# A change to a kernel

A Trainium2 kernel in raw Bass. Each change is traced through the code before it is run; then its result is given, and at the end why.

## The inputs

From the reference program:

~~~python
D_MODEL = 1024
BATCH = 1
SEQ = 1024
DEPTH = 1
DEC_BATCH = 8
DEC_SEQ = 1
PAST_LEN = 2048
PAGE_SIZE = 128
HEAD_DIM = 64
N_HEADS_SB = 8
SB_WIDTH = N_HEADS_SB * HEAD_DIM
SB_BLOCK = 128
SB_BIAS_INIT = -6.0
DIL_CONFIGS = ((128, 1), (512, 4), (2048, 16))
N_DIL_GROUPS = len(DIL_CONFIGS)
HEADS_PER_GROUP = 4
DIL_GROUP_WIDTH = HEADS_PER_GROUP * HEAD_DIM
DIL_WIDTH = N_DIL_GROUPS * DIL_GROUP_WIDTH
IN_SPLITS = (SB_WIDTH,) * 3 + (DIL_WIDTH,) * 3 + (D_MODEL,) * 2
IN_WIDTH = sum(IN_SPLITS)
ROPE_THETA = 10000.0
RMS_EPS = 1e-6
N_EXPERTS = 64
N_EXPERT_GROUPS = 8
TOPK_GROUPS = 4
TOP_K = 8
D_EXPERT = 256
D_SHARED = 256
ROUTED_SCALE = 2.5
MOE_BLOCK_PROMPT = 128
MOE_BLOCK_SAMPLE = 8
kernel_name = 'hybrid_stickbreak_dilated_moe_step'
F32 = jnp.float32
_drawn_inputs = setup_inputs
def setup_inputs(seed: int = 0) -> dict:
    key = jax.random.key(seed)
    ks = iter(jax.random.split(key, 32))
    def nrm(shape, scale=1.0):
        return jax.random.normal(next(ks), shape, jnp.float32) * scale
    def gain(shape):
        return 1.0 + nrm(shape, 0.02)
    n_pages = PAST_LEN // PAGE_SIZE
    n_used = DEC_BATCH * n_pages
    n_pool = n_used + max(1, n_used // 4)
    inp = {}
    inp['x_prompt'] = nrm((BATCH, SEQ, D_MODEL))
    inp['x_sample'] = nrm((DEC_BATCH, DEC_SEQ, D_MODEL))
    inp['cache_sb_kv'] = nrm((DEPTH, n_pool, PAGE_SIZE, 2, N_HEADS_SB, HEAD_DIM))
    inp['page_table'] = jax.random.permutation(next(ks), n_pool)[:n_used].reshape(DEC_BATCH, n_pages).astype(jnp.int32)
    for g, (win, _) in enumerate(DIL_CONFIGS):
        inp['cache_win%d_kv' % g] = nrm((DEPTH, DEC_BATCH, min(win, PAST_LEN), 2, HEADS_PER_GROUP, HEAD_DIM))
    inp['norm1_g'] = gain((DEPTH, D_MODEL))
    inp['w_in'] = nrm((DEPTH, D_MODEL, IN_WIDTH), D_MODEL ** -0.5)
    inp['qn_g'] = gain((DEPTH, HEAD_DIM))
    inp['kn_g'] = gain((DEPTH, HEAD_DIM))
    inp['sb_bias'] = SB_BIAS_INIT + nrm((DEPTH, N_HEADS_SB), 0.1)
    inp['w_br_a'] = nrm((DEPTH, SB_WIDTH, D_MODEL), SB_WIDTH ** -0.5)
    inp['w_br_b'] = nrm((DEPTH, DIL_GROUP_WIDTH, D_MODEL), DIL_GROUP_WIDTH ** -0.5)
    inp['w_out'] = nrm((DEPTH, D_MODEL, D_MODEL), D_MODEL ** -0.5)
    inp['norm2_g'] = gain((DEPTH, D_MODEL))
    inp['w_router'] = nrm((DEPTH, D_MODEL, N_EXPERTS), D_MODEL ** -0.5)
    inp['router_bias'] = nrm((DEPTH, N_EXPERTS), 0.01)
    inp['w_e_gate'] = nrm((DEPTH, N_EXPERTS, D_MODEL, D_EXPERT), D_MODEL ** -0.5)
    inp['w_e_up'] = nrm((DEPTH, N_EXPERTS, D_MODEL, D_EXPERT), D_MODEL ** -0.5)
    inp['w_e_down'] = nrm((DEPTH, N_EXPERTS, D_EXPERT, D_MODEL), D_EXPERT ** -0.5)
    inp['w_s_gate'] = nrm((DEPTH, D_MODEL, D_SHARED), D_MODEL ** -0.5)
    inp['w_s_up'] = nrm((DEPTH, D_MODEL, D_SHARED), D_MODEL ** -0.5)
    inp['w_s_down'] = nrm((DEPTH, D_SHARED, D_MODEL), D_SHARED ** -0.5)
    return inp
def setup_inputs(seed=0):
    import zlib
    import numpy as np
    out = dict(_drawn_inputs(seed))
    spreads = {}
    factors = {'qn_g': 3.554, 'kn_g': 3.178}
    for name, (base, spread) in spreads.items():
        noise = np.random.default_rng([zlib.crc32(name.encode()), seed]).standard_normal(out[name].shape)
        drawn = base * np.exp(spread * noise) if base else spread * noise
        out[name] = __import__('jax').numpy.asarray(drawn.astype(out[name].dtype))
    for name, factor in factors.items():
        out[name] = (out[name] * factor).astype(out[name].dtype)
    return out
~~~

## The kernel

This version passes the check below. Parts that the changes do not touch are left out, as marked.

~~~python
import math
from contextlib import ExitStack
import numpy as np
import concourse.bass as bass
from concourse import mybir
ALU = mybir.AluOpType
ACT = mybir.ActivationFunctionType
F32 = mybir.dt.float32
F32R = mybir.dt.float32r
I32 = mybir.dt.int32
AX_X = mybir.AxisListType.X
P = 128
D = 1024
S = 1024
NS = 8
T = S + NS
NT = S // P + 1
# ... lines 18 to 35 left out
DE = 256
BLK = 160
QT = 4
TAIL = BLK - P
UNITS = BLK // TAIL
# ... lines 41 to 46 left out
GATE_H0 = KC * S + SBW
GATE_W0 = GATE_H0 + KC * S + SBW
# ... lines 49 to 84 left out
STEP = [min(d, S // P) for d in DIL]
def by_residue(ap, g):
    return ap.rearrange("p (r l) -> p r l", r=STEP[g])
def build(nc, a, o):
# ... lines 89 to 93 left out
    scratch = dict(
        ht=dram("ht_scratch", [P, KC * T]),
        samp=dram("samp_scratch", [NS, 3 * SBW + 3 * DW]),
        dv=dram("dv_scratch", [S, DW]),
# ... lines 98 to 106 left out
    with ExitStack() as ctx:
# ... lines 108 to 117 left out
        with ExitStack() as attention:
            turned = attention.enter_context(nc.sbuf_tensor("turned", [P, 20, S], F32))
# ... lines 120 to 131 left out
def phase_project(nc, a, o, sc, ident, turned):
# ... lines 133 to 154 left out
    with ExitStack() as ctx:
# ... lines 156 to 187 left out
        pH = ctx.enter_context(nc.psum_tensor("pH", [P, D], F32))
# ... lines 189 to 206 left out
        hT_psum = sem("hT_psum")
# ... lines 208 to 243 left out
        def stores(i):
# ... lines 245 to 252 left out
            if n >= 3:
                for half in range(items[i]["w"] // GW):
# ... lines 255 to 262 left out
                    w0 = r0 - (S - min(WIN[g], S))
# ... lines 264 to 268 left out
        with nc.Block() as block:
# ... lines 270 to 348 left out
            def _(act):
# ... lines 350 to 369 left out
                def take_hT(t):
                    m = rows_of(t)
                    act.wait_ge(hT_psum, t + 1)
# ... lines 373 to 375 left out
                    act.activation(rawT(t), pH[:, :].rearrange("p (c t) -> p c t", t=P)[:, :, :m], ACT.Copy).then_inc(raw_ready, 1)
# ... lines 377 to 439 left out
            def _(dve):
# ... lines 441 to 445 left out
                def scale_x(t):
# ... lines 447 to 450 left out
                    if t >= 2:
                        dve.wait_ge(hT_psum, t - 1)
# ... lines 453 to 529 left out
            def _(pe):
                def turn_h(t):
# ... lines 532 to 536 left out
                    for c in range(KC):
                        last = pe.transpose(pH[:, c * P:c * P + m], hv[:, c, :], ident[:m, :m])
                    last.then_inc(hT_psum, 1)
# ... lines 540 to 586 left out
def phase_stick(nc, a, o, sc, ident, turned, oT, odT):
# ... lines 588 to 591 left out
    for hp in range(SBH // 2):
        for c in range(S // QC):
# ... lines 594 to 611 left out
    M0 = S // P // 2
# ... lines 613 to 623 left out
    with ExitStack() as ctx:
        sb = lambda name, shape, dt=F32: ctx.enter_context(nc.sbuf_tensor(name, shape, dt))
        sem = sc["semaphore"]
        v = sb("v_rows", [P, S // P, SBW])
# ... lines 628 to 630 left out
        before = sb("before", [P, P])
# ... lines 632 to 704 left out
        with nc.Block() as block:
# ... lines 706 to 736 left out
            def _(dve):
# ... lines 738 to 834 left out
                dve.tensor_copy(oT[:, :, S:T], s_cols).then_inc(s_out_copied, 1)
# ... lines 836 to 948 left out
            def _(pe):
# ... lines 950 to 952 left out
                for i in range(-1, TICKS):
                    j = i - 3
                    if 0 <= j < NI:
# ... lines 956 to 962 left out
                        n = it["hp"] * (S // QC) + it["c"]
# ... lines 964 to 1036 left out
def phase_windows(nc, a, o, sc, ident, turned, odT):
    HALF = S // P // 2
# ... lines 1039 to 1069 left out
    with ExitStack() as ctx:
# ... lines 1071 to 1152 left out
        with nc.Block() as block:
            @block.sync
            def _(sp):
# ... lines 1156 to 1158 left out
                for i in range(NI + 4):
# ... lines 1160 to 1173 left out
                    if j >= 0:
                        it = items[j]
                        sp.wait_ge(packed_ready, j + 1)
                        sp.dma_start(token_rows(sc["od"][it["g"], :S, :], it, it["b"]), packed[:, j % PR, :]).then_inc(packed_out[j % PR], 16)
# ... lines 1178 to 1182 left out
                    if i == PACK[1] + 1:
                        sp.wait_ge(s_packed_ready, 1)
                        for g in range(NG):
                            sp.dma_start(sc["od"][g, S:T, :], s_packed[:, g, :]).then_inc(s_packed_out, 16)
# ... lines 1187 to 1600 left out
def phase_out_route(nc, a, o, sc, ident, turned, expert_row, slot_info):
    NC = T // 3
    NF = DE // P
    NGU = 3 * NF
# ... lines 1605 to 1608 left out
    QW = D // QT
# ... lines 1610 to 1620 left out
    hid = late[:, at:at + NF * T].rearrange("p (f t) -> p f t", f=NF)
    at += NF * T
# ... lines 1623 to 1629 left out
    wd = spare[:, D:D + NF * D].rearrange("p (f n) -> p f n", f=NF)
    at = D + NF * D
# ... lines 1632 to 1637 left out
    by_unit = sc["table"].rearrange("(u p) a -> u (p a)", p=TAIL)
    assert UNITS * TAIL == BLK and (UNITS - 1) * TAIL == P
    assert T * TOPK // (P + 1) * TURN <= NBLK and (T * TOPK + E * (BLK - 1)) // BLK <= NBLK
    with ExitStack() as ctx:
# ... lines 1642 to 1662 left out
        before = sb("before_r", [P, P])
        ones = sb("ones_r", [P, P])
        earlier = sb("earlier", [P, EG, EG])
# ... lines 1666 to 1757 left out
        with nc.Block() as block:
# ... lines 1759 to 1806 left out
            def _(pool):
# ... lines 1808 to 1822 left out
                for q in range(UNITS):
                    pool.indirect_dma_start(table[:, 2 * q * TAIL:2 * (q + 1) * TAIL], None, by_unit,
# ... lines 1825 to 1837 left out
            def _(pe):
# ... lines 1839 to 1846 left out
                def decode_chunk(c):
                    for q in range(QT):
                        last = pe.matmul(pY[32 * q:32 * q + NS, 0, :QW], mixT[:, c, S:T], wo[c][:, q * QW:(q + 1) * QW],
# ... lines 1850 to 1896 left out
                def gate_up(i):
                    n, f = divmod(i, NF)
# ... lines 1899 to 1934 left out
                for t in range(NT):
# ... lines 1936 to 1938 left out
                    for k in range(2):
                        for f in range(NF):
                            last = pe.matmul(pY[:m, t % 2, k * 512:(k + 1) * 512], hid[:, f, t * P:t * P + m], wd[:, f, k * 512:(k + 1) * 512],
                                             start=(f == 0), stop=(f == NF - 1))
# ... lines 1943 to 2000 left out
            def _(dve):
# ... lines 2002 to 2058 left out
                def count_blocks():
# ... lines 2060 to 2066 left out
                    for j in range(CAP):
                        chain(dve.scalar_tensor_tensor(longs, count[:, :], float(j * TAIL), longs, ALU.is_gt, ALU.add))
# ... lines 2069 to 2099 left out
                def hidden(i):
                    n, f = divmod(i, NF)
# ... lines 2102 to 2125 left out
                for b in range(NT + 4):
# ... lines 2127 to 2132 left out
                    if b < NT:
# ... lines 2134 to 2136 left out
                        xt = x[:m, b % 2, :]
                        if b:
                            last = dve.tensor_tensor(xt, pY[:m, b % 2, :], xt, ALU.add)
                        else:
                            for q in range(QT):
                                last = dve.tensor_tensor(x[:NS, 0, q * QW:(q + 1) * QW], pY[32 * q:32 * q + NS, 0, :QW],
                                                         x[:NS, 0, q * QW:(q + 1) * QW], ALU.add)
                        last.then_inc(x1_ready, 1)
                        dve.wait_ge(x1_ready, b + 1)
                        dve.wait_ge(rms_ready, b + 1)
                        chain(dve.reciprocal(rstd[:m, b:b + 1], rms[:m, b:b + 1]))
                        dve.scalar_tensor_tensor(h2[:m, b % 2, :].rearrange("p (c q) -> p q c", c=KC), by_chunk(xt), rstd[:m, b:b + 1],
                                                 by_chunk(gain[:m, :]), ALU.mult, ALU.mult).then_inc(h2_ready, 1)
                        if 2 <= b + 1 < NP:
                            low_mix(b + 1)
                hidden(2)
                count_blocks()
                for i in range(3, NGU - 1):
                    hidden(i)
                dve.wait_ge(table_in, 16 * UNITS)
                chain(dve.tensor_copy(tablef, table_pair[:, :, 0]))
                for q in range(QT):
                    dve.tensor_copy(tail_weight[:, q * (BLK - P):(q + 1) * (BLK - P)], slot_weight[:, P:])
                    last = dve.tensor_scalar(tail_rows[:, q * (BLK - P):(q + 1) * (BLK - P)], tablef[:, P:], float(QT), float(q), ALU.mult, ALU.add)
                last.then_inc(tablef_ready, 1)
                dve.wait_ge(eb_psum, 1)
                dve.tensor_copy(expert_row[0:1, :NBLK], pR[0:1, :NBLK]).then_inc(row_ready, 1)
                hidden(NGU - 1)
                dve.wait_ge(table_psum, 1)
                dve.tensor_copy(slot_info[:, :, 0], pT[:, :NBLK]).then_inc(slots_ready, 1)
                dve.tensor_copy(slot_info[:, :, 1], pT[:, P:P + NBLK]).then_inc(slots_ready, 1)
                dve.tensor_copy(slot_info[:, :, 2].bitcast(F32), pT[:, 2 * P:2 * P + NBLK]).then_inc(slots_ready, 1)
                dve.tensor_copy(slot_info[:, :, 3].bitcast(F32), pT[:, 3 * P:3 * P + NBLK]).then_inc(slots_ready, 1)
                for t in range(NT):
                    m = rows_of(t)
                    dve.wait_ge(shared_ready, t + 1)
                    if t == 0:
                        dve.wait_ge(xs_in, 16 * NT)
                    if t >= 2:
                        dve.wait_ge(x2_out[t % 2], 16 * (t // 2))
                    dve.tensor_tensor(x2[:m, t % 2, :], pY[:m, t % 2, :], x1_row(t), ALU.add).then_inc(x2_ready, 1)
                dve.wait_ge(slots_ready, 4)
                dve.wait_ge(row_ready, 2)
def phase_experts(nc, a, o, sc, ident, turned, expert_row, slot_info):
    U = TURN
    NF = DE // P
    LONG, SHORT = 0, 1
    QW = D // QT
    JC = KC // QT
    LAG = 2
    FQ = DE // QT
    assert QT * TAIL == P
    h2_quarters = sc["h2"].rearrange("t (q n) -> (t q) n", q=QT)
    x2_quarters = sc["x2"].rearrange("t (q n) -> (t q) n", q=QT)
    w, rows, tail, y, y_tail = expert_buffers(turned)
    w_in, rows_in = sc["expert_in"]
    with ExitStack() as ctx:
        sb = lambda name, shape, dt=F32: ctx.enter_context(nc.sbuf_tensor(name, shape, dt))
        sem = sc["semaphore"]
        ghi = sb("w_gu_hi", [P, 2, 2, KC, DE], F32R)
        glo = sb("w_gu_lo", [P, 2, 2, KC, DE], F32R)
        whi = sb("w_e_hi", [P, 2, NF * D], F32R)
        wlo = sb("w_e_lo", [P, 2, NF * D], F32R)
        index = sb("index", [P, 2, 2], I32)
        target = sb("target", [P, 2, 4], I32)
        scale = target[:, :, :].bitcast(F32)
        xhi = sb("xT_hi", [P, 2, KC, P], F32R)
        xlo = sb("xT_lo", [P, 2, KC, P], F32R)
        xt = sb("xT_tail", [P, KC, TAIL])
        silu = sb("silu_e", [P, DE])
        hid = sb("hid_e", [P, NF, P])
        silu_q = sb("silu_tail", [P, FQ])
        hid_q = sb("hid_tail_q", [P, FQ])
        hhi = sb("hid_hi", [P, 2, NF, P], F32R)
        hlo = sb("hid_lo", [P, 2, NF, P], F32R)
        hid_t = sb("hid_tail", [P, NF, TAIL])
        pX = ctx.enter_context(nc.psum_tensor("pX", [P, 2, 512], F32))
        pG = ctx.enter_context(nc.psum_tensor("pG_e", [P, 2, DE], F32))
        pW = ctx.enter_context(nc.psum_tensor("pW_e", [P, 512], F32))
        pH = ctx.enter_context(nc.psum_tensor("pH_e", [P, 512], F32))
        pY = ctx.enter_context(nc.psum_tensor("pY_e", [P, D], F32))
        pQ = ctx.enter_context(nc.psum_tensor("pQ_e", [P, 512], F32))
        hT = pH[:, :NF * P].rearrange("p (f t) -> p f t", f=NF)
        gT = pH[:, NF * P:NF * P + NF * TAIL].rearrange("p (f t) -> p f t", f=NF)
        xT_turned = pW[:, 2 * FQ:2 * FQ + JC * P].rearrange("p (c n) -> p c n", c=JC)
        pick = ident[:, :].rearrange("p (f h t) -> p h f t", f=NF, h=2)
        y_out = sem("e_y_out")
        index_ready = sem("e_index_ready")
        target_ready = sem("e_target_ready")
        x_psum = sem("e_x_psum")
        xhi_ready = sem("e_xhi_ready")
        xlo_ready = sem("e_xlo_ready")
        xt_ready = sem("e_xt_ready")
        ghi_ready = sem("e_ghi_ready")
        glo_ready = sem("e_glo_ready")
        whi_ready = sem("e_whi_ready")
        wlo_ready = sem("e_wlo_ready")
        gu_ready = sem("e_gu_ready")
        gut_ready = sem("e_gut_ready")
        silu_ready = sem("e_silu_ready")
        hid_ready = sem("e_hid_ready")
        hid_q_ready = sem("e_hid_q_ready")
        hT_psum = sem("e_hT_psum")
        hhi_ready = sem("e_hhi_ready")
        silu_q_ready = sem("e_silu_q_ready")
        hlo_ready = sem("e_hlo_ready")
        hid_t_ready = sem("e_hid_t_ready")
        y_ready = sem("e_y_ready")
        tail_done = sem("e_tail_done")
# ... lines 2246 to 2252 stand in the diff
            def load_last(eng):
                assert T * TOPK > 2 * U * BLK
                return eng.value_load(expert_row[0:1, NBLK:NBLK + 1], min_val=1, max_val=NBLK // U - 2) + 1
            @block.sync
            def _(sp):
                def expert(it, j):
                    return sp.value_load(expert_row[0:1, bass.ds(it * U + j, 1)], min_val=0, max_val=E - 1)
                def load(e, r, k):
                    sp.dma_start(w[:, r, k, :], expert_weights(a, k, e)).then_inc(w_in[k][r], 16)
                def load_gate_up(it, j):
                    e = expert(it, j)
                    if seen(it, j, 2):
                        if j == LONG:
                            sp.wait_ge(gut_ready, it)
                            sp.nop(nofuse=True)
                        sp.wait_ge(glo_ready, it * (2 * U) + (2 * j - 2))
                    for k in range(2):
                        if seen(it, j, 2 - k):
                            load(e, j, k)
                def load_down(it, j):
                    e = expert(it, j)
                    if seen(it, j, 2):
                        if j == LONG:
                            sp.wait_ge(tail_done, it)
                            sp.nop(nofuse=True)
                        sp.wait_ge(wlo_ready, it * U + (j - 1))
                    load(e, j, 2)
                def body(it):
                    if seen(it, LONG, 1):
                        load_gate_up(it, LONG)
                        load_down(it - 1, SHORT)
                    load_gate_up(it, SHORT)
                    if seen(it, LONG, 1):
                        load_down(it, LONG)
                body(0)
                last = load_last(sp)
                with sp.Fori(1, last + 1) as it:
                    body(it)
                load_down(last, SHORT)
                sp.wait_ge(y_out, last * 48 + 48)
                sp.dma_start(o[1][:, 0], sc["x2"][S:T, :]).then_inc(copied, 16)
                sp.dma_start(half_rows(o[0][0], 0), half_rows(sc["x2"], 0)).then_inc(copied, 16)
                sp.wait_ge(copied, 48)
            @block.gpsimd
            def _(pool):
                def gather(it, j):
                    pool.wait_ge(x_psum, it * 5 if j == SHORT else it * 5 - 2)
                    pool.tensor_copy(index[:, j, :], slot_info[:, bass.ds(it * U + j, 1), 0:2]).then_inc(index_ready, 1)
                    pool.wait_ge(index_ready, it * U + (j - 1))
                    pool.nop(nofuse=True)
                    pool.indirect_dma_start(rows[j], None, sc["h2"], bass.IndirectOffsetOnAxis(ap=index[:, j, 0:1], axis=0),
                                            bounds_check=T - 1, oob_is_err=False).then_inc(rows_in[j], 16)
                    if j == LONG:
                        pool.indirect_dma_start(tail, None, h2_quarters, bass.IndirectOffsetOnAxis(ap=index[:, j, 1:2], axis=0),
                                                bounds_check=QT * T - 1, oob_is_err=False).then_inc(rows_in[j], 16)
                def aim(it, j):
                    pool.tensor_copy(target[:, j, :], slot_info[:, bass.ds(it * U + j, 1), :]).then_inc(target_ready, 1)
                def scatter(it, j):
                    pool.wait_ge(target_ready, it * U + (j + 1))
                    if seen(it, j, 1):
                        pool.wait_ge(y_out, it * 48 + 32 * j)
                    pool.wait_ge(y_copied, it * 3 + 2 * (j == SHORT) + 1)
                    pool.nop(nofuse=True)
                    pool.indirect_dma_start(sc["x2"], bass.IndirectOffsetOnAxis(ap=target[:, j, 0:1], axis=0), y[j], None,
                                            bounds_check=T - 1, oob_is_err=False, compute_op=ALU.add).then_inc(y_out, 16)
                    if j == LONG:
                        pool.wait_ge(y_copied, it * 3 + 2)
                        pool.nop(nofuse=True)
                        pool.indirect_dma_start(x2_quarters, bass.IndirectOffsetOnAxis(ap=target[:, j, 1:2], axis=0), y_tail, None,
                                                bounds_check=QT * T - 1, oob_is_err=False, compute_op=ALU.add).then_inc(y_out, 16)
                def body(it, old):
                    for j in range(U):
                        if old is not None:
                            aim(old, j)
                        if seen(it, j, 2):
                            gather(it, j)
                        if old is not None:
                            scatter(old, j)
                for it in range(LAG):
                    body(it, None)
                last = load_last(pool)
                with pool.Fori(LAG, last + 1) as it:
                    body(it, it - LAG)
                for n in range(LAG):
                    for j in range(U):
                        aim(last - (LAG - 1 - n), j)
                        scatter(last - (LAG - 1 - n), j)
                pool.wait_ge(y_out, last * 48 + 48)
                pool.nop(nofuse=True)
            @block.tensor
            def _(pe):
                def turn_tail(it):
                    pe.wait_ge(rows_in[LONG], it * 32 + 32)
                    if seen(it, LONG, 1):
                        pe.wait_ge(hid_q_ready, it)
                    for c in range(JC):
                        last = pe.transpose(xT_turned[:, c, :], tail[:, c * P:(c + 1) * P], ident[:, :])
                    last.then_inc(x_psum, 1)
                def turn_rows(it, j):
                    r = j
                    if j == SHORT:
                        pe.wait_ge(rows_in[SHORT], it * 16 + 16)
                    if seen(it, j, 1):
                        pe.wait_ge(xlo_ready, it * (2 * U) + 2 * j)
                    for q in range(2):
                        for c in range(4):
                            d0 = (4 * q + c) * P
                            last = pe.transpose(pX[:, q, c * P:(c + 1) * P], rows[r][:, d0:d0 + P], ident[:, :])
                        last.then_inc(x_psum, 1)
                def gate_up_tail(it):
                    pe.wait_ge(xt_ready, it + 1)
                    if seen(it, LONG, 1):
                        pe.wait_ge(hid_q_ready, it)
                    for k in range(2):
                        pe.wait_ge(w_in[k][LONG], it * 16 + 16)
                    for c in range(KC):
                        for q in range(QT):
                            f, h = divmod(q, 2)
                            f0 = c * DE + P * h + f
                            last = pe.matmul(pW[q * TAIL:(q + 1) * TAIL, :2 * FQ], xt[:, c, :],
                                             w[:, LONG, 0:2, f0:f0 + P - 1:NF], start=(c == 0), stop=(c == KC - 1))
                    last.then_inc(gut_ready, 1)
                def gate_up(it, j):
                    r = j % 2
                    pe.wait_ge(xlo_ready, it * (2 * U) + (2 * j + 2))
                    pe.wait_ge(glo_ready, it * (2 * U) + (2 * j + 2))
                    if seen(it, j, 1):
                        pe.wait_ge(hid_ready, it * U + j)
                    n = 0
                    for c in range(KC):
                        for xs, ws in ((xhi, ghi), (xhi, glo), (xlo, ghi)):
                            last = pe.matmul(pG[:, :, :], xs[:, r, c, :], ws[:, r, :, c, :], start=(n == 0), stop=(n == 3 * KC - 1))
                            n += 1
                    last.then_inc(gu_ready, 1)
                def turn_hidden(it, j):
                    pe.wait_ge(hid_ready, it * U + (j + 1))
                    if seen(it, j, 1):
                        pe.wait_ge(hlo_ready, it * U + j)
                    if j == SHORT:
                        pe.wait_ge(hid_t_ready, it + 1)
                    for f in range(NF):
                        last = pe.transpose(hT[:, f, :], hid[:, f, :], ident[:, :])
                    if j == LONG:
                        pe.wait_ge(hid_q_ready, it + 1)
                        for h in range(2):
                            last = pe.matmul(gT[64 * h:64 * h + 64, :, :], hid_q[:, :], pick[:, h], start=True, stop=True)
                    last.then_inc(hT_psum, 1)
                def down(it, j):
                    r = j % 2
                    pe.wait_ge(hlo_ready, it * U + (j + 1))
                    pe.wait_ge(wlo_ready, it * U + (j + 1))
                    if seen(it, j, 1):
                        pe.wait_ge(y_copied, it * 3 + j)
                    for h in range(2):
                        n = 0
                        for ht, wt in ((hhi, whi), (hhi, wlo), (hlo, whi)):
                            for f in range(NF):
                                last = pe.matmul(pY[:, h * 512:(h + 1) * 512], ht[:, r, f, :],
                                          wt[:, r, f * D + h * 512:f * D + (h + 1) * 512], start=(n == 0), stop=(n == 3 * NF - 1))
                                n += 1
                    last.then_inc(y_ready, 1)
                def down_tail(it):
                    pe.wait_ge(hid_t_ready, it + 1)
                    pe.wait_ge(w_in[2][LONG], it * 16 + 16)
                    if seen(it, LONG, 1):
                        pe.wait_ge(y_copied, it * 3 - 1)
                    for f in range(NF):
                        for q in range(QT):
                            last = pe.matmul(pQ[q * TAIL:(q + 1) * TAIL, :QW], hid_t[:, f, :], w[:, LONG, 2, f * D + q * QW:f * D + (q + 1) * QW],
                                             start=(f == 0), stop=(f == NF - 1))
                    last.then_inc(tail_done, 1)
                def body(it, which):
                    gate_up_tail(it)
                    turn_rows(it, SHORT)
                    gate_up(it, LONG)
                    if which != "first":
                        down(it - 1, SHORT)
                    turn_hidden(it, LONG)
                    if which != "last":
                        turn_tail(it + 1)
                        turn_rows(it + 1, LONG)
                    down_tail(it)
                    gate_up(it, SHORT)
                    down(it, LONG)
                    turn_hidden(it, SHORT)
                turn_tail(0)
                turn_rows(0, LONG)
                body(0, "first")
                last = load_last(pe)
                with pe.Fori(1, last) as it:
                    body(it, "middle")
                body(last, "last")
                down(last, SHORT)
            @block.scalar
            def _(act):
                def gu_high(it, j, k):
                    r = j % 2
                    act.wait_ge(w_in[k][r], it * (U * 8) + 16 * (j // 2 + 1))
                    if seen(it, j, 2):
                        act.wait_ge(gu_ready, it * U + (j - 1))
                    act.activation(ghi[:, r, k, :, :].rearrange("p c f -> p (c f)"), w[:, r, k, :], ACT.Copy).then_inc(ghi_ready, 1)
                def rows_high(it, j, q):
                    r = j % 2
                    act.wait_ge(x_psum, it * 5 + (2 * j + q + 2))
                    if seen(it, j, 2):
                        act.wait_ge(gu_ready, it * U + (j - 1))
                    act.activation(xhi[:, r, 4 * q:4 * q + 4, :], pX[:, q, :].rearrange("p (c t) -> p c t", t=P), ACT.Copy).then_inc(xhi_ready, 1)
                def w_high(it, j):
                    r = j % 2
                    act.wait_ge(w_in[2][r], it * (U * 8) + 16 * (j // 2 + 1))
                    if seen(it, j, 2):
                        act.wait_ge(y_ready, it * U + (j - 1))
                    act.activation(whi[:, r, :], w[:, r, 2, :], ACT.Copy).then_inc(whi_ready, 1)
                def gate_tail(it):
                    act.wait_ge(gut_ready, it + 1)
                    if seen(it, LONG, 1):
                        act.wait_ge(hid_q_ready, it)
                    act.activation(silu_q[:, :], pW[:, :FQ], ACT.Silu).then_inc(silu_q_ready, 1)
                def gate(it, j):
                    act.wait_ge(gu_ready, it * U + (j + 1))
                    if seen(it, j, 1):
                        act.wait_ge(hid_ready, it * U + j)
                    act.activation(silu[:, :], pG[:, 0, :], ACT.Silu).then_inc(silu_ready, 1)
                def hid_high(it, j):
                    r = j % 2
                    act.wait_ge(hT_psum, it * U + (j + 1))
                    if seen(it, j, 2):
                        act.wait_ge(y_ready, it * U + (j - 1))
                    act.activation(hhi[:, r, :, :], hT, ACT.Copy).then_inc(hhi_ready, 1)
                def put(it, j):
                    act.wait_ge(y_ready, it * U + (j + 1))
                    act.wait_ge(target_ready, it * U + (j + 1))
                    if seen(it, j, 2):
                        act.wait_ge(y_out, it * 48 if j == SHORT else it * 48 - 16)
                    act.activation(y[j], pY[:, :], ACT.Copy, scale=scale[:, j, 2:3]).then_inc(y_copied, 1)
                    if j == LONG:
                        act.activation(y_tail, pQ[:, :QW], ACT.Copy, scale=scale[:, j, 3:4]).then_inc(y_copied, 1)
                def body(it, which):
                    gate_tail(it)
                    rows_high(it, SHORT, 0)
                    rows_high(it, SHORT, 1)
                    gu_high(it, SHORT, 0)
                    gate(it, LONG)
                    gu_high(it, SHORT, 1)
                    hid_high(it, LONG)
                    w_high(it, LONG)
                    if which != "first":
                        put(it - 1, SHORT)
                    if which != "last":
                        rows_high(it + 1, LONG, 0)
                        rows_high(it + 1, LONG, 1)
                        gu_high(it + 1, LONG, 0)
                    gate(it, SHORT)
                    if which != "last":
                        gu_high(it + 1, LONG, 1)
                    w_high(it, SHORT)
                    hid_high(it, SHORT)
                    put(it, LONG)
                for k in range(2):
                    gu_high(0, 0, k)
                for q in range(2):
                    rows_high(0, 0, q)
                body(0, "first")
                last = load_last(act)
                with act.Fori(1, last) as it:
                    body(it, "middle")
                body(last, "last")
                put(last, SHORT)
                act.wait_ge(y_out, last * 48 + 48)
                act.dma_start(half_rows(o[0][0], 1), half_rows(sc["x2"], 1)).then_inc(copied, 16)
                act.wait_ge(copied, 48)
            @block.vector
            def _(dve):
                def gu_low(it, j, k):
                    r = j % 2
                    dve.wait_ge(ghi_ready, it * (2 * U) + (2 * j + k + 1))
                    if seen(it, j, 2):
                        dve.wait_ge(gu_ready, it * U + (j - 1))
                    dve.tensor_tensor(glo[:, r, k, :, :].rearrange("p c f -> p (c f)"), w[:, r, k, :],
                                      ghi[:, r, k, :, :].rearrange("p c f -> p (c f)").bitcast(F32), ALU.subtract).then_inc(glo_ready, 1)
                def rows_low(it, j, q):
                    r = j % 2
                    dve.wait_ge(xhi_ready, it * (2 * U) + (2 * j + q + 1))
                    if seen(it, j, 2):
                        dve.wait_ge(gu_ready, it * U + (j - 1))
                    dve.tensor_tensor(xlo[:, r, 4 * q:4 * q + 4, :], pX[:, q, :].rearrange("p (c t) -> p c t", t=P),
                                      xhi[:, r, 4 * q:4 * q + 4, :].bitcast(F32), ALU.subtract).then_inc(xlo_ready, 1)
                def take_tail(it):
                    dve.wait_ge(x_psum, it * 5 + 1)
                    if seen(it, LONG, 1):
                        dve.wait_ge(gut_ready, it)
                    dve.tensor_copy(xt[:, :, :].rearrange("p (q c) t -> p q c t", c=JC),
                                    xT_turned.rearrange("p c (q t) -> p q c t", q=QT)).then_inc(xt_ready, 1)
                def w_low(it, j):
                    r = j % 2
                    dve.wait_ge(whi_ready, it * U + (j + 1))
                    if seen(it, j, 2):
                        dve.wait_ge(y_ready, it * U + (j - 1))
                    dve.tensor_tensor(wlo[:, r, :], w[:, r, 2, :], whi[:, r, :].bitcast(F32), ALU.subtract).then_inc(wlo_ready, 1)
                def gate_tail(it):
                    if seen(it, LONG, 1):
                        dve.wait_ge(hT_psum, it * U - 1)
                    dve.wait_ge(silu_q_ready, it + 1)
                    dve.tensor_tensor(hid_q[:, :], silu_q[:, :], pW[:, FQ:2 * FQ], ALU.mult).then_inc(hid_q_ready, 1)
                def gate(it, j):
                    if seen(it, j, 1):
                        dve.wait_ge(hT_psum, it * U + j)
                    by_half = lambda ap: ap.rearrange("p (q f) -> p f q", f=NF)
                    dve.wait_ge(silu_ready, it * U + (j + 1))
# ... lines 2562 to 2573 stand in the diff
                    rows_low(it, SHORT, 1)
                    gu_low(it, SHORT, 0)
                    gate(it, LONG)
                    gu_low(it, SHORT, 1)
                    hid_low(it, LONG)
                    w_low(it, LONG)
                    if which != "last":
                        take_tail(it + 1)
                        rows_low(it + 1, LONG, 0)
                        rows_low(it + 1, LONG, 1)
                        gu_low(it + 1, LONG, 0)
                    gate(it, SHORT)
                    if which != "last":
                        gu_low(it + 1, LONG, 1)
                    w_low(it, SHORT)
                    hid_low(it, SHORT)
                take_tail(0)
                for k in range(2):
                    gu_low(0, 0, k)
                for q in range(2):
                    rows_low(0, 0, q)
                body(0, "first")
                last = load_last(dve)
                with dve.Fori(1, last) as it:
                    body(it, "middle")
                body(last, "last")
_INS = ['x_prompt', 'x_sample', 'cache_sb_kv', 'page_table', 'cache_win0_kv', 'cache_win1_kv', 'cache_win2_kv',
        'norm1_g', 'w_in', 'qn_g', 'kn_g', 'sb_bias', 'w_br_a', 'w_br_b', 'w_out', 'norm2_g', 'w_router', 'router_bias',
        'w_e_gate', 'w_e_up', 'w_e_down', 'w_s_gate', 'w_s_up', 'w_s_down']
_OUTS = ([(1, S, D), (NS, 1, D), (1, 1, S, 2, SBH, HD), (1, NS, 1, 2, SBH, HD)]
         + [s for w in WIN for s in ((1, 1, min(w, S), 2, GH, HD), (1, NS, w, 2, GH, HD))])
def shape_constants():
    c = {}
    i, j = np.arange(P)[:, None], np.arange(P)[None, :]
    c["ident"] = (i == j).astype(np.float32)
    c["ntri"] = -(i >= j).astype(np.float32)
    c["nones"] = -np.ones((P, P), np.float32)
    c["ones"] = np.ones((P, P), np.float32)
    g = np.arange(EG)
    c["earlier"] = np.broadcast_to((g[None, :] < g[:, None]).astype(np.float32), (P, EG, EG)).copy()
    tok = np.arange(NT)[None, :] * P + i
    c["valid"] = (tok < T).astype(np.float32)
    c["tokid"] = tok.astype(np.int32)
    c["turn_first"] = np.broadcast_to(np.arange(0, NBLK, TURN, dtype=np.float32), (P, NBLK // TURN)).copy()
    c["number"] = i.astype(np.float32)
    c["before"] = (i < j).astype(np.float32)
    jj = np.arange(2 * P)[None, :]
    c["band"] = np.where((jj >= i) & (jj <= i + P), 0, -BIG).astype(np.float32)
    share = DIL[2] // (S // P)
    c["pairs"] = np.where((i % share == j % share) & (j <= i), 0, -BIG).astype(np.float32)
    half = HD // 2
    inv = np.float32(10000.0) ** (-np.arange(half, dtype=np.float32) / np.float32(half))
    pos = np.zeros(NT * P, np.float32)
    pos[:S] = np.arange(S)
    pos[S:] = PAST
    ang = pos[:, None] * inv.astype(np.float32)[None, :]
    c["cos"] = np.cos(ang).astype(np.float32).reshape(NT, P, half).transpose(1, 0, 2).copy()
    c["sin"] = np.sin(ang).astype(np.float32).reshape(NT, P, half).transpose(1, 0, 2).copy()
    return c
def kernel(**inputs):
    import concourse.bacc as _bacc
    from concourse.bass_utils import run_bass_kernel_spmd as _run
    nc = _bacc.Bacc("TRN2", target_bir_lowering=False, num_devices=1)
    arrays, a = {}, {}
    given = {name: np.ascontiguousarray(inputs[name]) for name in _INS}
    given.update(shape_constants())
    for name, arr in given.items():
        arrays[f"in_{name}"] = arr
        a[name] = nc.dram_tensor(f"in_{name}", arr.shape, mybir.dt.from_np(arr.dtype), kind="ExternalInput").ap()
    o = [nc.dram_tensor(f"out_{i}", shape, F32, kind="ExternalOutput").ap() for i, shape in enumerate(_OUTS)]
    build(nc, a, o)
    r = _run(nc, [arrays], core_ids=[0])
    return tuple(r.results[0][f"out_{i}"] for i in range(len(_OUTS)))
~~~

## The check

Each version is built for the chip and then run in the instruction-level simulator with its race detector on. The run must end, and the outputs must be finite and agree with the reference within bounds. A version can fail by a data race, a semaphore race, a deadlock, NaN or inf, wrong values, a read of memory that it has not written, or a refusal by the build. The simulator fills memory that was never written with NaN and refuses most reads of bytes that still belong to an earlier tile.

## Change 1, to the kernel above

~~~diff
--- before.py
+++ after.py
@@ -2246,7 +2246,7 @@
         y_copied = sem("e_y_copied")
         copied = sem("c_copied")
         def half_rows(ap, h):
-            return ap[h * (S // 2):(h + 1) * (S // 2), :].rearrange("(p n) d -> p (n d)", p=P)
+            return ap[h * (S // 2):(h + 1) * (S // 2), :].rearrange("(n p a) d -> p n (a d)", a=2, n=2)
         def seen(it, j, back):
             return not isinstance(it, int) or it * U + j >= back
         with nc.Block() as block:
@@ -2562,12 +2562,15 @@
                     dve.tensor_tensor(hid[:, :, :], by_half(silu[:, :]), by_half(pG[:, 1, :]), ALU.mult).then_inc(hid_ready, 1)
                 def hid_low(it, j):
                     r = j % 2
+                    if j == LONG:
+                        dve.wait_ge(hT_psum, it * U + 1)
+                        if seen(it, LONG, 1):
+                            dve.wait_ge(tail_done, it)
+                        dve.tensor_copy(hid_t[:, :, :], gT).then_inc(hid_t_ready, 1)
                     dve.wait_ge(hhi_ready, it * U + (j + 1))
                     if seen(it, j, 2):
                         dve.wait_ge(y_ready, it * U + (j - 1))
                     dve.tensor_tensor(hlo[:, r, :, :], hT, hhi[:, r, :, :].bitcast(F32), ALU.subtract).then_inc(hlo_ready, 1)
-                    if j == LONG:
-                        dve.tensor_copy(hid_t[:, :, :], gT).then_inc(hid_t_ready, 1)
                 def body(it, which):
                     gate_tail(it)
                     rows_low(it, SHORT, 0)
~~~

### Trace

1. The hunks.
- Hunk 1: `half_rows` changes from `"(p n) d -> p (n d)", p=P` to `"(n p a) d -> p n (a d)", a=2, n=2`. It touches the two final DRAM-to-DRAM DMAs from `sc["x2"]` to `o[0][0]` and the semaphore `copied`.
- Hunk 2: in the DVE's `hid_low`, the copy `hid_t <- gT` moves from after the `hlo` subtract to the top. It gains waits on `hT_psum` and `tail_done`, and now comes before the wait on `hhi_ready`. It touches `pH` (both `hT` and `gT`), `hid_t` and `hid_t_ready`.

2. Hunk 1, shapes. The slice has S//2 = 512 rows, so p = 512/(2·2) = 128 and the view is [128, 2, 2048]. Row index is n·256 + p·2 + a, which covers 0..511 once each. Source and destination use the same function, so every element lands in its own place. The last dim is 2 adjacent rows, contiguous, 8 KiB. Each DMA still adds 16 to `copied`, and three DMAs meet `wait_ge(copied, 48)`. This hunk is sound.

3. Constants. LONG = 0 and SHORT = 1. `TURN` is not printed, but `x_psum` counts `it * 5` per turn (1 tail + 2 + 2), which gives U = 2. NF = 256/128 = 2 and TAIL = 32.

4. Can the new waits be met? `turn_hidden` increments `hT_psum` once per (it, j), so LONG of trip it brings it to 2·it + 1: 1 at it = 0, 3 at it = 1, 2·last + 1 at the end. The new wait `it * U + 1` is exactly that. It depends on `hid_ready` and `hid_q_ready`, which the DVE raises earlier in its body through `gate(it, LONG)` and `gate_tail(it)`. `tail_done` reaches `it` after `down_tail(it - 1)`, which needs only `hid_t_ready >= it` from the previous DVE trip. At it = 0, `seen(0, LONG, 1)` is 0 >= 1, false, so the wait is skipped. No cycle forms.

5. The data dependencies of the moved copy. `gT` is written by the two `pe.matmul(gT[64 * h:64 * h + 64, :, :], ...)`, and the last carries `then_inc(hT_psum, 1)`. The Trainium skill's "TensorE: Matmul & The Clock Gate" states that matmuls complete in program order, so that increment covers both, and the read follows the write. Overwriting `hid_t` against `down_tail(it - 1)` is closed by `dve.wait_ge(tail_done, it)`. The next PE write to `pH`, `turn_hidden(it, SHORT)`, waits `hid_t_ready >= it + 1` and `hlo_ready >= 2·it + 1`, which holds it off.

6. Where `gT` lies. `pH` is `[P, 512]` fp32, 2048 bytes per partition, one bank. `hT = pH[:, :NF * P]` is columns 0..255 (bytes 0..1023). `gT` is columns 256..319 (bytes 1024..1279). Both span all 128 partitions, so they share the bank in all four quadrants.

7. Who else touches that bank at that moment? ACT's `hid_high(it, LONG)` does `act.wait_ge(hT_psum, it * U + (j + 1))`, which is 2·it + 1, then `act.activation(hhi[:, r, :, :], hT, ACT.Copy).then_inc(hhi_ready, 1)`. That is the same semaphore value that now releases the DVE copy. Before the change the copy sat behind `dve.wait_ge(hhi_ready, it * U + (j + 1))`, so ACT's read of `pH` had completed. That ordering went with the move.

8. Does another line order the two reads? At it = 0 the DVE runs `gate(0, LONG)`, `gu_low(0, SHORT, 1)`, then the copy. `gu_low` waits `ghi_ready >= 4`, raised by `gu_high(0, SHORT, 1)`, the ACT instruction just before `hid_high(0, LONG)`, so it does not cover `hid_high`. In the other direction, ACT's waits in `hid_high` are `hT_psum` and, from later trips, `y_ready >= 2·it - 1`, a PE semaphore for `down(it - 1, LONG)`. Neither follows the DVE copy of trip it. `tail_done >= it` is also a PE signal from the previous trip. The same holds at it = 1, at a middle trip and at `last`. The ACT read of `hT` and the DVE read of `gT` are unordered on every trip, starting at it = 0.

9. Is read against read at disjoint columns a fault? The Trainium skill's "PSUM — Partial Sum Buffer" states that two different engines on one bank and quadrant collide, a ScalarE read with a VectorE read included, even at disjoint columns, and that guarding must be by bank and quadrant. The pair in step 8 is such a case. Their actual overlap in time depends on how long `gu_low` takes, but no semaphore separates them.

10. Remaining place. The `hlo` subtract keeps its wait on `hhi_ready`, and it shares an engine with the copy, so it adds no conflict. No semaphore count changes.

11. Weighing. Hunk 1 is harmless, the new waits are satisfiable, and the values copied are the right ones. The one fault is the unordered ACT and DVE access to the bank of `pH`, present from the first trip. The forecast is a PSUM bank conflict reported as a data race; a pass would need the detector to ignore read-read sharing of a bank.

Verdict before the run: it fails with a data race (chance of passing: 14 in 100).

### Result

The version failed with a data race.

~~~text
PsumBankConflict: PSUM bank conflict (core 0): DVE READ(pH_e) and the earlier Activation READ(pH_e) both use PSUM bank 4, partitions 0-31, and nothing orders them: the earlier instruction is Activation instruction #914 and engine DVE is only synchronized with Activation instructions through #913.
Prior Instruction I-17664 : ACT Activation wait:S[e_hT_psum]>=1 out=[dt.float32r@hid_hi_set:[[512, 128], [1, 256]]] in=[dt.float32@pH_e_set:[[512, 128], [1, 256]], 0, 1, 0] func=ActivationFunctionType.Copy  update:S[e_hhi_ready]++1
Current Instruction I-17916 : DVE TensorCopy wait:S[e_hT_psum]>=1 out=[dt.float32@hid_tail_set:[[64, 128], [1, 64]]] in=[dt.float32@pH_e_set+256:[[512, 128], [1, 64]]]  update:S[e_hid_t_ready]++1
~~~

## Trying a fix

Step 8 found it: Activation #914 is `hid_high(0, LONG)` on `pH_e` columns 0..255, the DVE TensorCopy reads `gT` from column 256, and #913 is the last ACT instruction covered. Making ACT wait for `hid_t_ready` orders them and keeps the early copy.

~~~diff
--- before.py
+++ after.py
@@ -2477,4 +2477,6 @@
                     r = j % 2
                     act.wait_ge(hT_psum, it * U + (j + 1))
+                    if j == LONG:
+                        act.wait_ge(hid_t_ready, it + 1)
                     if seen(it, j, 2):
                         act.wait_ge(y_ready, it * U + (j - 1))
~~~

ACT reads `hT` of LONG only after the copy of the same trip has raised `hid_t_ready` to `it + 1`; the subtract still follows `hhi_ready`. The new risk is a cycle: before the copy the DVE needs `gu_high(it, SHORT, 1)`, which ACT issues before `hid_high`, and `tail_done >= it`, which PE reaches before `turn_hidden(it, LONG)`. Neither closes one. The counts match at every trip, so a pass is likely. Chance of passing: 93 in 100.

The patched version passed the check.

The run confirms that the new wait orders the two reads and that the counts work; the patched version was not run on a chip. It cures the fault and keeps both hunks. It gives up the freedom of ACT's `hT` read to start before the copy. Placing the copy after `dve.wait_ge(hhi_ready, it * U + (j + 1))` would order the pair the other way, but it would give up the copy's early place.

## Why change 1 failed

The rule is that accesses by two engines to one PSUM bank and quadrant need an order between them, reads and disjoint columns included. The check applies it, and the Trainium skill's "PSUM — Partial Sum Buffer" agrees. Before the change, the DVE's wait on `hhi_ready` supplied that order. A chip would be harmed where the reads overlap, with a collision error and wrong data (not run).

The trace in hindsight. Step 8 decided it; steps 6, 7 and 9 supplied the shared bank, the lost ordering and the rule. One clause is too strong: step 4 says `down_tail(it - 1)` needs only `hid_t_ready >= it`, but it also waits on `w_in[2][LONG]` and, once `seen` holds, on `y_copied`; the patched version keeps these waits, so they close no cycle. Step 3 inferred U = 2 with `TURN` left out; the failing run shows only it = 0, where the wait is 1 for any U. The result settles step 11's doubt: the detector does report read against read in one bank, on the first trip. The patched version keeps the new `half_rows`, which supports step 2.

To carry over. When a PSUM access is moved ahead of a wait on another engine's semaphore, check every other engine's reads and writes of the same bank and quadrant, whatever their columns, for another ordering, since that wait may have been the only one.
